# A change to a kernel

A Trainium2 kernel in raw Bass. Each change is traced through the code before it is run; then its result is given, and at the end why.

## The inputs

From the reference program:

~~~python
D_MODEL = 1024
BATCH = 1
SEQ = 256
DEPTH = 2
N_MIXERS = 2
N_GLA_LAYERS = (DEPTH + 1) // 2
N_SB_LAYERS = DEPTH // 2
D_FF = 2816
EPS = 1e-6
GLA_HEADS = 4
GLA_DK = D_MODEL // 2
GLA_DV = D_MODEL
GLA_HK = GLA_DK // GLA_HEADS
GLA_HV = GLA_DV // GLA_HEADS
GLA_GATE_RANK = 16
GLA_GATE_TAU = 16.0
GLA_CHUNK = 64
GLA_IN_COLS = GLA_DK + GLA_DK + GLA_DV + GLA_DV + GLA_GATE_RANK
SB_HEADS = 16
SB_HD = D_MODEL // SB_HEADS
SB_QBLOCK = 128
SB_IN_COLS = 3 * D_MODEL
DEPTH_2 = 1
D_MIX = D_MODEL
D_CONV = D_MIX // 2
D_ATTN = D_MIX - D_CONV
CONV_WIDTH = 3
CONV_GROUPS = 8
HEAD_DIM = 64
V_DIM = 2 * HEAD_DIM
N_HEADS = D_ATTN // V_DIM
Q_WIDTH = N_HEADS * 2 * HEAD_DIM
D_IN = 3 * D_CONV + 2 * Q_WIDTH + N_HEADS * V_DIM
Q_BLOCK = 128
N_EXPERT_GROUPS = 4
EXPERTS_PER_GROUP = 8
TOP_K = 2
D_EXPERT = D_MODEL // 2
_drawn_inputs = setup_inputs
def setup_inputs(seed=0):
    out = dict(first_inputs(seed))
    for name, value in second_inputs(seed + 1).items():
        if name != "x":
            out[name + "_2"] = value
    return out
def setup_inputs(seed=0):
    import zlib
    import numpy as np
    out = dict(_drawn_inputs(seed))
    spreads = {}
    factors = {'conv_out_g_2': 12.511,
     'q_norm_g_2': 4.094,
     'k_norm_g_2': 4.936,
     'lambda_k2_2': 3.907,
     'attn_subln_g_2': 13.408,
     'lambda_q1_2': 2.948,
     'ffn_norm_g_2': 5.352}
    for name, (base, spread) in spreads.items():
        noise = np.random.default_rng([zlib.crc32(name.encode()), seed]).standard_normal(out[name].shape)
        drawn = base * np.exp(spread * noise) if base else spread * noise
        out[name] = __import__('jax').numpy.asarray(drawn.astype(out[name].dtype))
    for name, factor in factors.items():
        out[name] = (out[name] * factor).astype(out[name].dtype)
    return out
~~~

## The kernel

This version passes the check below. Parts that the changes do not touch are left out, as marked.

~~~python
from contextlib import ExitStack
import numpy as np
import concourse.bass as bass
from concourse import mybir
F32 = mybir.dt.float32
F32R = mybir.dt.float32r
I32 = mybir.dt.int32
U32 = mybir.dt.uint32
ALU = mybir.AluOpType
ACT = mybir.ActivationFunctionType
AX = mybir.AxisListType.X
P = 128
TOKENS = 256
TT = TOKENS // P
D = 1024
KD = D // P
EPS = 1e-6
BANK = 512
# ... lines 19 to 24 left out
IN_CHUNKS = 6
# ... lines 26 to 30 left out
GLA_COLS = IN_CHUNKS * BANK + GLA_RANK
LEVELS = [64, 32, 16, 8, 4, 2, 1]
SB_HEADS, SB_HD = 16, 64
GROUP = 4
SB_GROUPS = SB_HEADS // GROUP
DA_HEADS, DA_HD, DA_V = 4, 64, 128
D_CONV = 512
CONV_W = 3
LAMBDA_INIT = 0.8 - 0.6 * float(np.exp(-0.3 * 0))
NEG = -1e30
GROUPS, PER_GROUP, EXPERTS = 4, 8, 32
# ... lines 42 to 54 left out
def build(nc, t, out):
    ctx = ExitStack()
    with ctx:
# ... lines 58 to 74 left out
        square = sb("square", [P, D])
        proj = sb("proj", [P, TT, GLA_COLS])
        stat = sb("stat", [P, 64])
        eps = sb("eps", [P, 1])
# ... lines 79 to 93 left out
        SCRATCH = 10752
        scratch = sb("scratch", [P, SCRATCH])
# ... lines 96 to 102 left out
        psum = ctx.enter_context(nc.psum_tensor("psum", [P, 8, BANK], F32))
        def banks(a, n=1):
            return psum[:, a:a + n, :].rearrange("p b n -> p (b n)")
# ... lines 106 to 113 left out
        pool_step, dve_step, act_step = sem("pool_step"), sem("dve_step"), sem("act_step")
        x_loaded, gain_loaded = [sem("x_loaded0"), sem("x_loaded1")], [sem("gain_loaded0"), sem("gain_loaded1")]
        small_loaded, mix_loaded = sem("small_loaded"), sem("mix_loaded")
# ... lines 117 to 123 left out
        in_first, in_copied = sem("in_first"), [sem("in_copied0"), sem("in_copied1")]
        g = {n: sem("gla_" + n) for n in ("rank", "rank_sb", "rankT", "rankT_sb", "z", "z_read", "ln", "qkT", "q_sb",
                                          "k_sb", "diff", "decay", "scaled", "scores", "kept", "out", "sq", "silu", "summed", "roots")}
        s = {n: sem("sb_" + n) for n in ("qkT", "qk_sb", "z", "z_sb", "ln", "sp", "sums", "arg", "exp", "w",
                                         "out", "out_sb", "even")}
        m = {n: sem("mix_" + n) for n in ("u", "zeros", "stored", "shifted", "qk", "qkT", "q_sb", "k_sb", "dots",
# ... lines 130 to 137 left out
        w_in = {"gla_in": t["gla_w_in"][0], "sb_in": t["sb_w_in"][0], "mix_in": t["w_in_2"][0]}
# ... lines 139 to 145 left out
        H_ORDER = ["n0", "n1", "gla", "n2", "n3", "n4", "sb", "n5", "n7", "mix", "n8"]
# ... lines 147 to 149 left out
        more_raw = scratch[:, SCRATCH - RING * SLOT:]
# ... lines 151 to 159 left out
        def piece_loads(sp, p, r, parts):
            slots = RING if p < MOE + RING else 2 * RING
            if p >= RING or not isinstance(r, int):
                sp.wait_ge(split, p - slots + 1 + scales_with(r, 3))
            if p == MOE + RING:
                sp.wait_ge(h_ready, 2 * H_ORDER.index("mix") + TT)
            for dst, src in parts:
                sp.dma_start(dst, src).then_inc(landed_of(p, r)[0], 16)
        def round_piece(act, p, r=0):
# ... lines 169 to 171 left out
            act.activation(high[:, p % RING, :], raw_of(p), ACT.Copy).then_inc(rounded, 1)
# ... lines 173 to 180 left out
        def gate_up_parts(p, w_gate, w_up, half, col):
            dst = raw_of(p).rearrange("p (k n) -> p k n", k=4)
            rows = slice(half * 4 * P, (half + 1) * 4 * P)
            return [(dst[:, :, i * CHUNK:(i + 1) * CHUNK],
                     w[rows, bass.ds(col, CHUNK)].rearrange("(k p) n -> p k n", p=P)) for i, w in enumerate((w_gate, w_up))]
        def down_parts(p, w_down, row):
# ... lines 187 to 195 stand in the diff
        def two_k(buf, p):
            return buf[:, p % RING, :].rearrange("p (k n) -> p k n", k=2)
        def ffn_loads(sp, i):
            b = FIRST_PIECE[f"ffn{i}"]
            w_gate, w_up, w_down = ffns[i]
            for half in range(2):
                piece_loads(sp, b + half, 0, gate_up_parts(b + half, w_gate, w_up, half, 0))
            with sp.Fori(0, N_CHUNKS - 1) as c:
                for half in range(2):
                    piece_loads(sp, b + 2 + half, c, gate_up_parts(b + 2 + half, w_gate, w_up, half, (c + 1) * CHUNK))
                piece_loads(sp, b + 4, c, down_parts(b + 4, w_down, c * CHUNK))
            last = b + FFN_PIECES - 1
            piece_loads(sp, last, 0, down_parts(last, w_down, (N_CHUNKS - 1) * CHUNK))
        def in_loads(sp, name):
# ... lines 210 to 216 stand in the diff
                piece_loads(sp, p, 0, down_parts(p, w_out[name], j * 2 * P))
        X_COUNT = {1: 0, 2: 2, 3: 4, 4: 6, 5: 8, 6: 10, 8: 14}
        Y_COUNT = {1: 0, 2: 1, 3: 2, 4: 3, 5: 4, 6: 5, 8: 6}
        def x_count(k, tt):
            if k == 7:
                return X_COUNT[6] + 2 * tt + 2
# ... lines 223 to 225 left out
        def add_y(dve, k, tt, scale, last_piece):
# ... lines 227 to 230 left out
            dve.scalar_tensor_tensor(x[:, tt, :], Y[tt], scale, x[:, tt, :], ALU.mult, ALU.add).then_inc(x_ready, 1)
        def scale_x(dve, step, k, tt):
            dve.wait_ge(roots, norm_no(k, tt) + 1)
            step(dve.reciprocal(stat[:, 4 + tt:5 + tt], stat[:, 2 + tt:3 + tt]))
# ... lines 235 to 239 left out
            dve.scalar_tensor_tensor(to[:, tt, :], x[:, tt, :], stat[:, 4 + tt:5 + tt], gain[:, k % 2, :], ALU.mult,
                                     ALU.mult).then_inc(x_ready if k == 6 else h_ready, 1)
        def norm_dve(dve, step, k, scale=1.0, last_piece=None):
            n = TURN_OF_NORM[k]
            if k:
                add_y(dve, k, 0, scale, last_piece)
            scale_x(dve, step, k, 0)
            if k:
                add_y(dve, k, 1, scale, last_piece)
# ... lines 249 to 261 left out
        def root(act, k, tt):
# ... lines 263 to 268 left out
            act.activation(square[:, :], x[:, tt, :], ACT.Square, accum_out=stat[:, tt:tt + 1]).then_inc(squares, 1)
            act.wait_ge(squares, norm_no(k, tt) + 1)
            act.activation(stat[:, 2 + tt:3 + tt], stat[:, tt:tt + 1], ACT.Sqrt, scale=1.0 / D,
                           bias=eps[:, :]).then_inc(roots, 1)
# ... lines 273 to 299 left out
        def turn_act(act, n, tt):
            for j in range(2):
                act.wait_ge(turned, 4 * n + 2 * tt + j + 1)
                act.activation(turn_bank(hT_high, tt, j), bank_of_turn(tt, j), ACT.Copy).then_inc(turn_high, 1)
# ... lines 304 to 373 left out
        def gate_dve(dve, count):
            for tt in range(TT):
                dve.wait_ge(gate_ready, count + tt + 1 - 2)
                dve.tensor_tensor(act_tok[:, tt, :], gate[:, tt, :], GU[tt][:, CHUNK:2 * CHUNK],
                                  ALU.mult).then_inc(act_ready, 1)
        def flat(buf):
            return buf[:, :, :].rearrange("p k n -> p (k n)")
        def ffn_act(act, i):
            b, done = FIRST_PIECE[f"ffn{i}"], N_CHUNKS * i
            def chunk(p, r, number, gu_used):
# ... lines 384 to 387 left out
                act.activation(flat(aT_high), TURN_A, ACT.Copy).then_inc(a_high, 1)
# ... lines 389 to 392 left out
        def ffn_dve(dve, i):
# ... lines 394 to 396 left out
                gate_dve(dve, number * 2)
                split_piece(dve, p + 1, r)
                dve.wait_ge(a_high, number)
                dve.tensor_tensor(flat(aT_low), TURN_A, flat(aT_high).bitcast(F32), ALU.subtract).then_inc(a_low, 1)
                split_piece(dve, p + 2, r)
            chunk(b + 2, 0, done + 1)
# ... lines 403 to 408 stand in the diff
                q = b + 2 * n + half
                pe.wait_ge(split, q + 1)
                for k in range(4):
                    kk, tok = 4 * half + k, slice(tt * P, (tt + 1) * P)
                    ins = product(pe, banks(2 * (n % 3) + tt), hT_high[:, kk, tok], hT_low[:, kk, tok],
                                  four_k(high, q)[:, k, :], four_k(low, q)[:, k, :], start=kk == 0, stop=kk == KD - 1)
                if tt == 1:
                    ins.then_inc(used, 1)
                elif half == 1:
                    ins.then_inc(in_first, 1)
            turn_pe(pe, turn, who, 0)
            turned_tile(pe, turn, 0)
            products(0, 0, 0)
            turn_pe(pe, turn, who, 1)
            products(0, 1, 0)
            turned_tile(pe, turn, 1)
            for half in range(2):
                products(0, half, 1)
            for n in range(1, IN_CHUNKS):
                between(n)
                if n >= 3:
                    for c in in_copied:
                        pe.wait_ge(c, done + n - 2)
                for half in range(2):
                    for tt in range(TT):
                        products(n, half, tt)
        def in_act(act, name, between=lambda n: None):
            b, done = FIRST_PIECE[name], IN_CHUNKS * IN_ORDER.index(name)
            for n in range(IN_CHUNKS):
# ... lines 438 to 444 stand in the diff
            b = FIRST_PIECE[name]
            for n in range(IN_CHUNKS):
# ... lines 447 to 453 stand in the diff
                eng.wait_ge(c, IN_CHUNKS * (IN_ORDER.index(name) + 1))
        def out_pe(pe, name, turn, who):
            b = FIRST_PIECE[name]
            def products(j, tt):
                p = b + j
                pe.wait_ge(split, p + 1)
                for k in range(2):
                    for n in range(2):
                        tok, cols = slice(tt * P, (tt + 1) * P), slice(n * BANK, (n + 1) * BANK)
# ... lines 463 to 467 left out
                elif j == OUT_PIECES - 1:
# ... lines 469 to 491 left out
        geq, gek = square[:, 0:512], square[:, 512:1024]
# ... lines 493 to 501 left out
        GATE_Z = banks(6, 2)
# ... lines 503 to 506 left out
        def gla_pe(pe):
            def between(n):
# ... lines 509 to 528 left out
                elif n in (4, 5):
                    if n == 4:
                        pe.wait_ge(g["z_read"], 2)
                    else:
                        pe.wait_ge(g["q_sb"], 1)
# ... lines 534 to 540 left out
                    ins.then_inc(g["qkT"], 1)
            in_pe(pe, "gla_in", 1, "n1", between)
            wait_proj(pe, "gla_in")
            for n, B in enumerate(STEPS):
# ... lines 545 to 547 left out
                else:
                    q, k = gq, gk
                    pe.wait_ge(g["q_sb"], 1)
                    pe.wait_ge(g["k_sb"], 1)
# ... lines 552 to 564 left out
                ins.then_inc(g["scores"], 1)
# ... lines 566 to 578 left out
        def gla_act(act, step):
            def between(n):
                if n == 0:
                    act.wait_ge(g["rank"], 1)
                    act.activation(grank, TURN_A[:, 0:TT * GLA_RANK], ACT.Copy).then_inc(g["rank_sb"], 1)
                elif n == 2:
                    act.wait_ge(g["z"], 1)
                    for hd in range(GLA_HEADS):
                        c = slice(hd * TOKENS, (hd + 1) * TOKENS)
                        ins = act.activation(gabs[:, c], GATE_Z[:, c], ACT.Abs, bias=bgk[:, hd:hd + 1])
                    ins.then_inc(g["z_read"], 1)
                    act.wait_ge(g["z_read"], 2)
                    step(act.activation(gabs, gabs, ACT.Exp, scale=-1.0))
                    act.activation(glog, gabs, ACT.Ln, bias=ones[:, 0:1]).then_inc(g["ln"], 1)
                elif n == 3:
                    act.wait_ge(g["qkT"], 1)
                    act.activation(gq, GATE_Z, ACT.Copy, scale=float(GLA_K) ** -0.5).then_inc(g["q_sb"], 1)
            in_act(act, "gla_in", between)
            round_piece(act, FIRST_PIECE["gla_out"] + 2)
            for n, B in enumerate(STEPS[1:]):
# ... lines 599 to 602 left out
                act.activation(gek, gdiff_k[n % 2], ACT.Exp, scale=-1.0 / GLA_TAU).then_inc(g["decay"], 1)
            for tt in range(TT):
                act.activation(proj[:, tt, 2048:3072], proj[:, tt, 2048:3072], ACT.Silu).then_inc(g["silu"], 1)
            act.activation(stat[:, 60:61], eps[:, :], ACT.Sqrt)
            for tt in range(TT):
# ... lines 608 to 610 left out
                act.activation(square[:, :], Y[tt], ACT.Square).then_inc(g["sq"], 1)
                act.wait_ge(g["summed"], tt + 1)
                act.activation(stat[:, 16 + 4 * tt:20 + 4 * tt], stat[:, 8 + 4 * tt:12 + 4 * tt], ACT.Sqrt, scale=1.0 / GLA_V,
                               bias=eps[:, :]).then_inc(g["roots"], 1)
# ... lines 615 to 617 left out
        def gla_dve(dve, step):
# ... lines 619 to 628 left out
            def between(n):
                if n == 1:
                    dve.wait_ge(g["rankT"], 1)
                    dve.tensor_copy(grankT[0:GLA_RANK, :], TURN_X[0:GLA_RANK, 0:TOKENS]).then_inc(g["rankT_sb"], 1)
                elif n == 2:
                    dve.wait_ge(g["z_read"], 1)
                    for hd in range(GLA_HEADS):
                        c = slice(hd * TOKENS, (hd + 1) * TOKENS)
                        ins = dve.tensor_scalar(glogsig[:, c], GATE_Z[:, c], bgk[:, hd:hd + 1], 0.0, ALU.add, ALU.min)
                    ins.then_inc(g["z_read"], 1)
                elif n == 3:
                    dve.wait_ge(g["z_read"], 2)
                    dve.wait_ge(g["ln"], 1)
                    step(dve.tensor_tensor(glogsig, glogsig, glog, ALU.subtract))
                    for hd in range(GLA_HEADS):
                        c = slice(hd * TOKENS, (hd + 1) * TOKENS)
                        ins = dve.tensor_tensor_scan(gb[:, c], ones[:, :], glogsig[:, c], 0.0, ALU.mult, ALU.add)
                    step(ins)
                elif n == 4:
                    for i in range(2):
                        dve.memset(gqs[i], 0.0)
                        ins = dve.memset(gks[i], 0.0)
                    step(ins)
                    diff(0)
                    diff(1)
                    dve.wait_ge(g["qkT"], 2)
                    dve.tensor_copy(gk, GATE_Z).then_inc(g["k_sb"], 1)
            in_dve(dve, "gla_in", between)
            split_piece(dve, FIRST_PIECE["gla_out"] + 2)
            dve.wait_ge(g["q_sb"], 1)
            dve.wait_ge(g["k_sb"], 1)
            for n, B in enumerate(STEPS[1:]):
                dve.wait_ge(g["decay"], n + 1)
                if n >= 2:
                    dve.wait_ge(g["scores"], n)
# ... lines 664 to 667 left out
                dve.tensor_tensor(pairs(gks[to], B)[:, :, 0:B], pairs(gk, B)[:, :, 0:B],
                                  gek.rearrange("p (m n) -> p m n", **w), ALU.mult).then_inc(g["scaled"], 1)
# ... lines 670 to 673 left out
            for tt in range(TT):
                sums, root, inverse = (stat[:, a + 4 * tt:a + 4 * tt + 4] for a in (8, 16, 24))
                dve.wait_ge(g["sq"], tt + 1)
                dve.tensor_reduce(sums, square[:, :].rearrange("p (a b) -> p a b", b=GLA_V), AX, ALU.add).then_inc(g["summed"], 1)
# ... lines 678 to 685 left out
                dve.tensor_tensor(h[:, tt, :], h[:, tt, :], proj[:, tt, 2048:3072], ALU.mult).then_inc(h_ready, 1)
# ... lines 687 to 689 left out
        def keep(dve, n):
            dve.wait_ge(g["scores"], n + 1)
            src = banks(2 + 2 * (n % 2), 2)
# ... lines 693 to 695 left out
            if B == P:
                dve.tensor_copy(gcross, src[:, 0:GLA_HEADS * P]).then_inc(g["kept"], 1)
# ... lines 698 to 700 left out
            dve.copy_predicated(gscore.rearrange("p (b n) -> p b n", n=P), mask,
                                src.rearrange("p (b n) -> p b n", n=P)).then_inc(g["kept"], 1)
# ... lines 703 to 713 left out
        def turn_columns(pe, dst, off, tiles, signal):
            for k in range(tiles):
                for tt in range(TT):
                    ins = pe.transpose(dst[:, k * TOKENS + tt * P:k * TOKENS + (tt + 1) * P],
                                       proj[:, tt, off + k * P:off + (k + 1) * P], ident[:, :])
            ins.then_inc(signal, 1)
        def sb_pe(pe):
            def between(n):
                if n < 2:
                    return
                for c in in_copied:
                    pe.wait_ge(c, IN_CHUNKS + n - 1)
                if n > 2:
                    pe.wait_ge(s["qk_sb"], n - 2)
                turn_columns(pe, banks(6, 2), (n - 2) * BANK, KD // 2, s["qkT"])
# ... lines 729 to 731 left out
            def dots(gr):
                if gr:
                    pe.wait_ge(s["z_sb"], gr)
                z = banks(0, 3)
                for i in (0, 2, 1, 3):
                    rows, at = slice(SB_HD * (i % 2), SB_HD * (i % 2 + 1)), (2 * gr + i // 2) * TOKENS
                    c = place(i)
                    pe.matmul(z[:, c * TOKENS:(c + 1) * TOKENS], sk_T[rows, at:at + P], sq_T[rows, at:at + TOKENS],
                              start=True, stop=True, skip_group_check=True)
                    if i >= 2:
                        if i == 3:
                            pe.wait_ge(s["even"], gr + 1)
                        for ii in (i - 2, i):
                            c, at = place(ii), (2 * gr + ii // 2) * TOKENS
                            ins = pe.matmul(z[:, GROUP * TOKENS + c * P:GROUP * TOKENS + (c + 1) * P],
                                            sk_T[rows, at + P:at + TOKENS], sq_T[rows, at + P:at + TOKENS],
                                            start=True, stop=True, skip_group_check=True)
                        if i == 2:
                            ins.then_inc(s["even"], 1)
                ins.then_inc(s["z"], 1)
# ... lines 752 to 784 left out
        def sb_act(act, step):
            def between(n):
                if n in (1, 2):
                    act.wait_ge(s["qkT"], n)
                    act.activation(sq_T[:, (n - 1) * D:n * D], banks(6, 2), ACT.Copy,
                                   scale=float(SB_HD) ** -0.5).then_inc(s["qk_sb"], 1)
            in_act(act, "sb_in", between)
            round_piece(act, FIRST_PIECE["sb_out"] + 2)
            def softplus_tail(gr):
# ... lines 794 to 799 left out
                act.activation(v, v, ACT.Ln, bias=ones[:, 0:1]).then_inc(s["ln"], 1)
# ... lines 801 to 810 left out
        def sb_dve(dve, step):
            def between(n):
                if n in (3, 4):
                    dve.wait_ge(s["qkT"], n)
                    dve.tensor_copy(sk_T[:, (n - 3) * D:(n - 2) * D], banks(6, 2)).then_inc(s["qk_sb"], 1)
            in_dve(dve, "sb_in", between)
            split_piece(dve, FIRST_PIECE["sb_out"] + 2)
            mask = strict[:, :].rearrange("p (o n) -> p o n", o=1).to_broadcast([P, GROUP, P])
            def copy_z(gr):
                dve.wait_ge(s["z"], gr + 1)
                dve.tensor_copy(sz[gr], banks(0, 3)).then_inc(s["z_sb"], 1)
            def softplus(gr):
# ... lines 823 to 825 left out
                step(dve.scalar_tensor_tensor(v, sz[gr], 0.0, v, ALU.max, ALU.add))
                dve.tensor_tensor(early(v), early(v), mask, ALU.mult)
                dve.tensor_tensor(late_part(v), late_part(v), mask, ALU.mult).then_inc(s["sp"], 1)
            def copy_out(gr):
                dve.wait_ge(s["out"], gr + 1)
                src = banks(6 + gr % 2)
                for tt in range(TT):
                    ins = dve.tensor_copy(h[:, tt, gr * TOKENS:(gr + 1) * TOKENS], src[:, tt * TOKENS:(tt + 1) * TOKENS])
# ... lines 834 to 841 left out
            for gr in range(SB_GROUPS):
                w = sz[gr]
                dve.wait_ge(s["sums"], gr + 1)
                dve.tensor_tensor(w, w, banks(3, 3), ALU.subtract).then_inc(s["arg"], 1)
                dve.wait_ge(s["exp"], gr + 1)
                for part in (early, late_part):
                    ins = dve.scalar_tensor_tensor(part(w), part(w), 1.0, mask, ALU.min, ALU.mult)
# ... lines 849 to 858 left out
        mqT, mkT = area.take(1024), area.take(1024)
# ... lines 860 to 862 left out
        maT = [area.take(3 * P) for _ in range(2)]
        shifted = [area.take(TT * D_CONV) for _ in range(2)]
        conv_w = area.take(CONV_W * D_CONV)
        conv_gain = area.take(D_CONV)
        msquare = scratch[:, 2048:4096]
        params = levels[:, :, :].rearrange("p a n -> p (a n)")
# ... lines 869 to 883 stand in the diff
                if hd >= 2:
                    pe.wait_ge(m["dots_sb"], hd - 1)
                for c in range(2):
                    rows, at, dst = slice(DA_HD * c, DA_HD * (c + 1)), hd * TOKENS, banks(2 * (hd % 2) + c)
                    pe.matmul(dst[:, 0:P], mqT[rows, at:at + P], mkT[rows, at:at + P], start=True, stop=True,
                              skip_group_check=True)
                    ins = pe.matmul(dst[:, P:3 * P], mqT[rows, at + P:at + TOKENS], mkT[rows, at:at + TOKENS],
# ... lines 891 to 905 stand in the diff
                pe.matmul(banks(6)[:, col], a[:, 0:P], v0, start=hd == 0, stop=True, skip_group_check=True)
                pe.matmul(banks(7)[:, col], a[:, P:2 * P], v0, start=hd == 0, stop=False, skip_group_check=True)
                ins = pe.matmul(banks(7)[:, col], a[:, 2 * P:], v1, start=False, stop=True, skip_group_check=True)
# ... lines 909 to 924 stand in the diff
                    for c in range(2):
                        at, col = c * 3 * P, 8 * (hd % 2) + 2 * tt + c
                        ins = act.activation(mexp[hd % 2][:, at + lo:at + hi], mdot[hd % 2][:, at + lo:at + hi], ACT.Exp,
# ... lines 928 to 974 stand in the diff
                src = psum[:, 2 * (hd % 2):2 * (hd % 2) + 2, 0:3 * P]
                dve.wait_ge(m["dots"], hd + 1)
                at = 8 * (hd % 2)
                ins = dve.tensor_tensor(v, src, mask, ALU.add)
                ins.then_inc(m["dots_sb"], 1)
                dve.wait_ge(m["dots_sb"], hd + 1)
                dve.tensor_reduce(stat[:, 32 + at:34 + at], v[:, :, 0:P], AX, ALU.max)
# ... lines 982 to 990 stand in the diff
                v = stat[:, 48 + at:52 + at].rearrange("p (a c) -> p a c", c=2)[:, :, 1]
                step(dve.tensor_scalar(v, v, params[:, 516:517], None, ALU.mult))
                if hd >= 2:
                    dve.wait_ge(m["aT"], hd - 1)
                for tt, lo, hi in ((0, 0, P), (1, P, 3 * P)):
                    n = 48 + at + 2 * tt
                    second = mexp[hd % 2][:, 3 * P + lo:3 * P + hi]
                    step(dve.tensor_scalar(second, second, stat[:, n + 1:n + 2], None, ALU.mult))
# ... lines 999 to 1019 stand in the diff
            for tt in range(TT):
                turn_dve(dve, MIX_TURN, tt)
            out_dve(dve, "mix_out")
        def mix_pool(pool, step):
            pool.wait_ge(x_ready, X_COUNT[5] + 2)
            loads = [(conv_w, t["conv_w_2"][0].rearrange("k n -> (k n)")), (conv_gain, t["conv_out_g_2"][0]),
                     (qk_gain[:, 0:64], t["q_norm_g_2"][0]), (qk_gain[:, 64:128], t["k_norm_g_2"][0]),
                     (sub_gain, t["attn_subln_g_2"][0])]
            loads += [(lam_in[:, 64 * i:64 * i + 64], t[f"lambda_{n}_2"][0]) for i, n in enumerate(("q1", "q2", "k1", "k2"))]
            for dst, src in loads:
                pool.dma_start(dst, src.partition_broadcast(P)).then_inc(mix_loaded, 16)
        def mix_conv_pool(pool, step):
            pool.wait_ge(m["u"], 1)
            pool.dma_start(conv_rows[CONV_W - 1:, :].rearrange("(a p) n -> p a n", p=P), both(XC, D_CONV)).then_inc(m["stored"], 16)
            pool.wait_ge(m["stored"], 16)
            pool.wait_ge(m["zeros"], 16)
            for i in range(2):
                pool.dma_start(by_tile(shifted[i]), conv_rows[1 - i:1 - i + TOKENS, :].rearrange("(a p) n -> p a n", p=P)
                               ).then_inc(m["shifted"], 16)
            pool.wait_ge(m["shifted"], 32)
            pool.wait_ge(mix_loaded, 9 * 16)
            def weight(i):
                return conv_w[:, i * D_CONV:(i + 1) * D_CONV].rearrange("p (o n) -> p o n", o=1).to_broadcast([P, TT, D_CONV])
            acc = both(XC, D_CONV)
            pool.tensor_tensor(acc, acc, weight(2), ALU.mult)
            pool.tensor_tensor(by_tile(shifted[0]), by_tile(shifted[0]), weight(1), ALU.mult)
# ... lines 1046 to 1051 stand in the diff
        def take(n, dt=F32):
            taken[0] += n
            assert taken[0] <= TT * GLA_COLS
            v = pa[:, taken[0] - n:taken[0]]
            return v if dt is F32 else v.bitcast(dt)
        iota = take(SLOTS)
# ... lines 1058 to 1081 left out
        ROUTE = banks(0)
        CNT = TT * (GROUPS + EXPERTS)
        SLOT_ROWS = banks(7)
# ... lines 1085 to 1087 left out
        gu_rest, gu_sum = [[scratch[:, i * D + c * BANK:i * D + (c + 1) * BANK] for c in range(2)] for i in range(2)]
        ITEM_Y = banks(6, 2)
# ... lines 1090 to 1092 left out
        def route_dve(dve, step):
# ... lines 1094 to 1098 left out
            lg = by_tile(logits)
            step(dve.tensor_copy(by_tile(group_pad)[:, :, 0:GROUPS], lg[:, :, 0:GROUPS]))
            for tt in range(TT):
                c = slice(8 * tt, 8 * tt + 8)
# ... lines 1103 to 1127 left out
            dve.tensor_tensor(gap, by_tile(top)[:, :, 1], by_tile(top)[:, :, 0], ALU.subtract).then_inc(e["gexp_in"], 1)
# ... lines 1129 to 1137 left out
            half = TT * EXPERTS
            dve.tensor_tensor(takes_any, takes[:, 0:half], takes[:, half:], ALU.add).then_inc(e["picked"], 1)
# ... lines 1140 to 1167 left out
            dve.tensor_scalar(from_slot, slot_of, float(SLOTS), None, ALU.add).then_inc(e["slots"], 1)
# ... lines 1169 to 1225 left out
        def moe_pool(pool, step):
# ... lines 1227 to 1236 left out
            def pick(i):
# ... lines 1238 to 1240 left out
                pool.tensor_scalar(from_slot, from_slot, -float(SLOTS), None, ALU.add).then_inc(e["pick_parts"], 1)
# ... lines 1242 to 1248 left out
                pool.tensor_tensor(picks, pick_by_k[:, 0:TT * SLOTS], pick_by_k[:, TT * SLOTS:], ALU.add).then_inc(e["picks"], 1)
            def spread_of(i):
                pool.tensor_scalar(own_slot, own_slot, float(SLOTS), None, ALU.add).then_inc(e["spread_parts"], 1)
# ... lines 1252 to 1258 left out
                pool.tensor_tensor(spread, spread_part[:, 0:TOKENS], spread_part[:, TOKENS:],
                                          ALU.add).then_inc(e["spreads"], 1)
# ... lines 1261 to 1358 left out
        def moe_act(act):
# ... lines 1360 to 1363 left out
            def inner_high(i):
                act.wait_ge(e["a_turned"], i + 1)
                act.activation(AT[:, :, 0:SLOTS], slots_a, ACT.Copy).then_inc(e["a_high"], 1)
            def rows_high(i):
                act.wait_ge(e["x_turned"], i + 1)
                act.activation(XT[:, :, 0:SLOTS], slots_x, ACT.Copy).then_inc(e["x_high"], 1)
            def rest(chunk, used_value):
                act.wait_ge(used, used_value)
                act.activation(gu_rest[chunk][0:SLOTS, :], GU[chunk][SLOTS:P, :], ACT.Copy).then_inc(e["gu_rest"], 1)
# ... lines 1373 to 1375 left out
            def result(used_value):
                act.wait_ge(used, used_value)
                act.activation(y_high, ITEM_Y, ACT.Copy).then_inc(e["y_high"], 1)
            round_piece(act, MOE + 2)
            act.wait_ge(e["slot_rows"], 1)
            act.activation(slot_rows, SLOT_ROWS, ACT.Copy).then_inc(e["slot_rows_sb"], 1)
# ... lines 1382 to 1408 left out
        def moe_dve(dve, step):
# ... lines 1410 to 1421 left out
            def add_rest(chunk, count):
                dve.wait_ge(e["gu_rest"], count)
                dve.tensor_tensor(gu_sum[chunk][0:SLOTS, :], GU[chunk][0:SLOTS, :], gu_rest[chunk][0:SLOTS, :],
                                  ALU.add).then_inc(e["gu_sum"], 1)
            def inner(chunk, count):
# ... lines 1427 to 1429 left out
                dve.scalar_tensor_tensor(act_tok[0:SLOTS, chunk, :], gate[0:SLOTS, chunk, :], share_slot[0:SLOTS, :],
                                         gu_sum[chunk][0:SLOTS, CHUNK:2 * CHUNK], ALU.mult, ALU.mult).then_inc(e["act"], 1)
# ... lines 1432 to 1465 left out
            for tt in range(TT):
                dve.tensor_tensor(x[:, tt, :], Y[tt], x[:, tt, :], ALU.add).then_inc(final, 1)
# ... lines 1468 to 1488 left out
        def _(pool):
            n_steps = [0]
            def step(ins):
                n_steps[0] += 1
                ins.then_inc(pool_step, 1)
                pool.wait_ge(pool_step, n_steps[0])
# ... lines 1495 to 1505 left out
            for dst, src in ((router[:, :, 0:GROUPS], t["w_router_group_2"]), (router[:, :, GROUPS:], t["w_router_expert_2"])):
                pool.dma_start(dst, src[0].rearrange("(k p) n -> p k n", p=P)).then_inc(small_loaded, 16)
            pool.memset(eps[:, :], EPS).then_inc(eps_set, 1)
# ... lines 1509 to 1539 left out
        def _(act):
            n_steps = [0]
            def step(ins):
                n_steps[0] += 1
                ins.then_inc(act_step, 1)
                act.wait_ge(act_step, n_steps[0])
# ... lines 1546 to 1552 left out
            act.activation(flat(gkw_high), flat(gkw), ACT.Copy).then_inc(small_high, 1)
# ... lines 1554 to 1569 left out
            def step(ins):
                n_steps[0] += 1
                ins.then_inc(dve_step, 1)
                dve.wait_ge(dve_step, n_steps[0])
# ... lines 1574 to 1623 left out
~~~

## The check

Each version is built for the chip and then run in the instruction-level simulator with its race detector on. The run must end, and the outputs must be finite and agree with the reference within bounds. A version can fail by a data race, a semaphore race, a deadlock, NaN or inf, wrong values, a read of memory that it has not written, or a refusal by the build. The simulator fills memory that was never written with NaN and refuses most reads of bytes that still belong to an earlier tile. The race detector takes semaphore waits and drains, with what follows from them, as order. Queue order serves between TensorE's matmuls and transposes, except in the row-tile case below; on another engine it does not order a compute instruction's write after an earlier compute instruction's read, whatever the distance. It also counts as data races, when nothing orders them, two engines on one PSUM bank and 32-partition quadrant, reads included; two matmuls from different row tiles of one tiling mode into one bank and quadrant; and two Pool instructions in which different Q7 cores both read or both write the same 16 partitions, the cores being counted from each operand's start partition. A wait on an engine's compute instruction covers its earlier compute instructions. Most reads of SBUF or PSUM bytes last written under another tensor's name are refused, padding included.

## Change 1, to the kernel above

~~~diff
--- before.py
+++ after.py
@@ -187,9 +187,9 @@
             dst = raw_of(p).rearrange("p (k n) -> p k n", k=2)
             src = w_down[bass.ds(row, 2 * P), :].rearrange("(k p) n -> p k n", p=P)
             return [(dst[:, i, :], src[:, i, :]) for i in range(2)]
-        def in_parts(p, w, half, n):
+        def in_parts(p, w, half, n, name):
             dst = raw_of(p).rearrange("p (k n) -> p k n", k=4)
-            src = w[half * 4 * P:(half + 1) * 4 * P, n * BANK:(n + 1) * BANK].rearrange("(k p) n -> p k n", p=P)
+            src = w[half * 4 * P:(half + 1) * 4 * P, columns(name, n)].rearrange("(k p) n -> p k n", p=P)
             return [(dst[:, 2 * i:2 * i + 2, :], src[:, 2 * i:2 * i + 2, :]) for i in range(2)]
         def four_k(buf, p):
             return buf[:, p % RING, :].rearrange("p (k n) -> p k n", k=4)
@@ -210,7 +210,7 @@
             for n in range(IN_CHUNKS):
                 for half in range(2):
                     p = FIRST_PIECE[name] + 2 * n + half
-                    piece_loads(sp, p, 0, in_parts(p, w_in[name], half, n))
+                    piece_loads(sp, p, 0, in_parts(p, w_in[name], half, n, name))
         def out_loads(sp, name):
             for j in range(OUT_PIECES):
                 p = FIRST_PIECE[name] + j
@@ -403,6 +403,9 @@
             with dve.Fori(0, N_CHUNKS - 1) as c:
                 chunk(b + 5, c, c + (done + 2))
         IN_ORDER = ["gla_in", "sb_in", "mix_in"]
+        def columns(name, n):
+            c = (3, 4, 0, 2, 1, 5)[n] if name == "mix_in" else n
+            return slice(c * BANK, (c + 1) * BANK)
         def in_pe(pe, name, turn, who, between=lambda n: None):
             b, done = FIRST_PIECE[name], IN_CHUNKS * IN_ORDER.index(name)
             def products(n, half, tt):
@@ -438,7 +441,7 @@
                 round_piece(act, b + 2 * n + 2)
                 round_piece(act, b + 2 * n + 3)
                 act.wait_ge(in_first, done + n + 1)
-                act.activation(proj[:, 0, n * BANK:(n + 1) * BANK], banks(2 * (n % 3)),
+                act.activation(proj[:, 0, columns(name, n)], banks(2 * (n % 3)),
                                ACT.Copy).then_inc(in_copied[0], 1)
                 between(n)
         def in_dve(dve, name, between=lambda n: None):
@@ -447,7 +450,7 @@
                 split_piece(dve, b + 2 * n + 2)
                 split_piece(dve, b + 2 * n + 3)
                 dve.wait_ge(used, b + 2 * n + 2)
-                dve.tensor_copy(proj[:, 1, n * BANK:(n + 1) * BANK], banks(2 * (n % 3) + 1)).then_inc(in_copied[1], 1)
+                dve.tensor_copy(proj[:, 1, columns(name, n)], banks(2 * (n % 3) + 1)).then_inc(in_copied[1], 1)
                 between(n)
         def wait_proj(eng, name):
             for c in in_copied:
@@ -869,15 +872,19 @@
         qk_gain, sub_gain, lam_in = params[:, 0:128], params[:, 128:256], params[:, 256:512]
         XC, BG, CG, QK, VV = 0, D_CONV, 2 * D_CONV, 3 * D_CONV, 5 * D_CONV
         QK_GROUPS = 2 * 2 * DA_HEADS
+        conv_sum, conv_root = params[:, 520:536], params[:, 536:552]
         def both(off, n):
             return proj[:, :, off:off + n]
         def by_tile(v):
             return v.rearrange("p (a n) -> p a n", a=TT)
         def mix_pe(pe):
-            in_pe(pe, "mix_in", 8, "n7")
-            pe.wait_ge(m["qk"], 1)
-            turn_columns(pe, banks(0, 2), QK, DA_HEADS, m["qkT"])
-            turn_columns(pe, banks(2, 2), QK + D_CONV, DA_HEADS, m["qkT"])
+            def between(n):
+                if n == 5:
+                    pe.wait_ge(m["qk"], 1)
+                    turn_columns(pe, banks(6, 2), QK, DA_HEADS, m["qkT"])
+            in_pe(pe, "mix_in", 8, "n7", between)
+            wait_proj(pe, "mix_in")
+            turn_columns(pe, banks(0, 2), QK + D_CONV, DA_HEADS, m["qkT"])
             pe.wait_ge(m["q_sb"], 1)
             pe.wait_ge(m["k_sb"], 1)
             def dots(hd):
@@ -891,15 +898,16 @@
                                     start=True, stop=True, skip_group_check=True)
                 ins.then_inc(m["dots"], 1)
             dots(0)
+            dots(1)
             for hd in range(DA_HEADS):
-                if hd + 1 < DA_HEADS:
-                    dots(hd + 1)
                 pe.wait_ge(m["a"], hd + 1)
                 if hd >= 2:
                     pe.wait_ge(m["aT_sb"], hd - 1)
                 for j in range(3):
                     ins = pe.transpose(banks(4 + hd % 2)[:, j * P:(j + 1) * P], ma[hd % 2][:, j * P:(j + 1) * P], ident[:, :])
                 ins.then_inc(m["aT"], 1)
+                if hd + 2 < DA_HEADS:
+                    dots(hd + 2)
                 pe.wait_ge(m["aT_sb"], hd + 1)
                 a, col = maT[hd % 2], slice(hd * DA_V, (hd + 1) * DA_V)
                 v0, v1 = (proj[:, tt, VV + hd * DA_V:VV + (hd + 1) * DA_V] for tt in range(TT))
@@ -909,16 +917,22 @@
             ins.then_inc(m["out"], 1)
             out_pe(pe, "mix_out", MIX_TURN, "mix")
         def mix_act(act, step):
-            in_act(act, "mix_in")
+            def between(n):
+                if n == 1:
+                    for c in in_copied:
+                        act.wait_ge(c, 2 * IN_CHUNKS + 2)
+                    act.activation(by_tile(msquare), both(QK, 2 * D_CONV), ACT.Square).then_inc(m["qk_sq"], 1)
+                elif n == 3:
+                    act.wait_ge(m["qk_sum"], 1)
+                    act.activation(stat[:, 0:32], stat[:, 32:64], ACT.Sqrt, scale=1.0 / DA_HD,
+                                   bias=eps[:, :]).then_inc(m["qk_root"], 1)
+                elif n == 4:
+                    act.wait_ge(m["qkT"], 1)
+                    act.activation(mqT, banks(6, 2), ACT.Copy, scale=float(DA_HD) ** -0.5).then_inc(m["q_sb"], 1)
+            in_act(act, "mix_in", between)
             round_piece(act, FIRST_PIECE["mix_out"] + 2)
-            wait_proj(act, "mix_in")
-            act.activation(by_tile(msquare), both(QK, 2 * D_CONV), ACT.Square).then_inc(m["qk_sq"], 1)
-            act.wait_ge(m["qk_sum"], 1)
-            act.activation(stat[:, 0:32], stat[:, 32:64], ACT.Sqrt, scale=1.0 / DA_HD, bias=eps[:, :]).then_inc(m["qk_root"], 1)
             act.wait_ge(m["lam"], 1)
             act.activation(params[:, 514:516], params[:, 512:514], ACT.Exp).then_inc(m["lam_exp"], 1)
-            act.wait_ge(m["qkT"], 1)
-            act.activation(mqT, banks(0, 2), ACT.Copy, scale=float(DA_HD) ** -0.5).then_inc(m["q_sb"], 1)
             def softmax(hd):
                 act.wait_ge(m["bias"], hd + 1)
                 for tt, lo, hi in ((0, 0, P), (1, P, 3 * P)):
@@ -928,47 +942,61 @@
                                              bias=stat[:, 4 + col:5 + col], accum_out=stat[:, 16 + col:17 + col])
                 ins.then_inc(m["exp"], 1)
             softmax(0)
+            softmax(1)
             for hd in range(DA_HEADS):
-                if hd + 1 < DA_HEADS:
-                    softmax(hd + 1)
                 act.wait_ge(m["aT"], hd + 1)
                 act.activation(maT[hd % 2], banks(4 + hd % 2)[:, 0:3 * P], ACT.Copy).then_inc(m["aT_sb"], 1)
-            act.wait_ge(m["conv"], 1)
+                if hd + 2 < DA_HEADS:
+                    softmax(hd + 2)
+                if hd == 1:
+                    act.wait_ge(m["conv"], 1)
+                    act.activation(both(CG, D_CONV), both(XC, D_CONV), ACT.Square).then_inc(m["sq"], 1)
+                if hd == 2:
+                    act.wait_ge(m["sum"], 1)
+                    act.activation(conv_root, conv_sum, ACT.Sqrt, scale=8.0 / D_CONV, bias=eps[:, :]).then_inc(m["root"], 1)
             act.wait_ge(m["out"], 1)
-            act.activation(by_tile(scratch[:, 2048:3072]), both(XC, D_CONV), ACT.Square)
-            act.activation(square[:, :], banks(6, 2), ACT.Square).then_inc(m["sq"], 1)
-            act.wait_ge(m["sum"], 1)
-            act.activation(stat[:, 32:48], stat[:, 0:16], ACT.Sqrt, scale=8.0 / D_CONV, bias=eps[:, :])
-            act.activation(stat[:, 48:56], stat[:, 16:24], ACT.Sqrt, scale=1.0 / DA_V, bias=eps[:, :]).then_inc(m["root"], 1)
+            for tt in range(TT):
+                act.activation(square[:, tt * D_CONV:(tt + 1) * D_CONV], banks(6 + tt), ACT.Square).then_inc(m["sq"], 1)
+                act.wait_ge(m["sum"], tt + 2)
+                act.activation(stat[:, 48 + 4 * tt:52 + 4 * tt], stat[:, 16 + 4 * tt:20 + 4 * tt], ACT.Sqrt,
+                               scale=1.0 / DA_V, bias=eps[:, :]).then_inc(m["root"], 1)
             for tt in range(TT):
                 turn_act(act, MIX_TURN, tt)
             out_act(act, "mix_out")
         def mix_dve(dve, step):
-            in_dve(dve, "mix_in")
+            def between(n):
+                if n == 2:
+                    dve.wait_ge(m["qk_sq"], 1)
+                    dve.tensor_reduce(stat[:, 32:64], msquare.rearrange("p (a n) -> p a n", n=DA_HD), AX,
+                                      ALU.add).then_inc(m["qk_sum"], 1)
+                elif n == 3:
+                    dve.wait_ge(mix_loaded, 9 * 16)
+                    dve.wait_ge(m["qk_root"], 1)
+                    step(dve.reciprocal(stat[:, 32:64], stat[:, 0:32]))
+                    gains_qk = qk_gain.rearrange("p (a o n) -> p a o n", a=2, o=1).to_broadcast([P, 2, QK_GROUPS // 2, DA_HD])
+                    for tt in range(TT):
+                        v = proj[:, tt, QK:QK + 2 * D_CONV]
+                        v3, v4 = v.rearrange("p (a n) -> p a n", n=DA_HD), v.rearrange("p (a b n) -> p a b n", a=2, n=DA_HD)
+                        r = stat[:, 32 + 16 * tt:48 + 16 * tt].rearrange("p (a o) -> p a o", o=1).to_broadcast(
+                            [P, QK_GROUPS, DA_HD])
+                        step(dve.tensor_tensor(v3, v3, r, ALU.mult))
+                        ins = dve.tensor_tensor(v4, v4, gains_qk, ALU.mult)
+                    ins.then_inc(m["qk"], 1)
+                elif n == 4:
+                    for c in in_copied:
+                        dve.wait_ge(c, 2 * IN_CHUNKS + 4)
+                    dve.tensor_tensor(both(XC, D_CONV), both(XC, D_CONV), both(CG, D_CONV), ALU.mult).then_inc(m["u"], 1)
+                    step(dve.tensor_tensor(lam_in[:, 0:128], lam_in[:, 0:128], lam_in[:, 128:256], ALU.mult))
+                    dve.tensor_reduce(params[:, 512:514], lam_in[:, 0:128].rearrange("p (a n) -> p a n", n=DA_HD), AX,
+                                      ALU.add).then_inc(m["lam"], 1)
+                    dve.tensor_scalar(sub_gain, sub_gain, 1.0 - LAMBDA_INIT, None, ALU.mult)
+            in_dve(dve, "mix_in", between)
             split_piece(dve, FIRST_PIECE["mix_out"] + 2)
-            wait_proj(dve, "mix_in")
-            dve.tensor_tensor(both(XC, D_CONV), both(XC, D_CONV), both(CG, D_CONV), ALU.mult).then_inc(m["u"], 1)
-            dve.wait_ge(m["qk_sq"], 1)
-            dve.tensor_reduce(stat[:, 32:64], msquare.rearrange("p (a n) -> p a n", n=DA_HD), AX, ALU.add).then_inc(m["qk_sum"], 1)
-            dve.wait_ge(mix_loaded, 9 * 16)
-            step(dve.tensor_tensor(lam_in[:, 0:128], lam_in[:, 0:128], lam_in[:, 128:256], ALU.mult))
-            dve.tensor_reduce(params[:, 512:514], lam_in[:, 0:128].rearrange("p (a n) -> p a n", n=DA_HD), AX,
-                              ALU.add).then_inc(m["lam"], 1)
-            dve.wait_ge(m["qk_root"], 1)
-            step(dve.reciprocal(stat[:, 32:64], stat[:, 0:32]))
-            gains_qk = qk_gain.rearrange("p (a o n) -> p a o n", a=2, o=1).to_broadcast([P, 2, QK_GROUPS // 2, DA_HD])
-            for tt in range(TT):
-                v = proj[:, tt, QK:QK + 2 * D_CONV]
-                v3, v4 = v.rearrange("p (a n) -> p a n", n=DA_HD), v.rearrange("p (a b n) -> p a b n", a=2, n=DA_HD)
-                r = stat[:, 32 + 16 * tt:48 + 16 * tt].rearrange("p (a o) -> p a o", o=1).to_broadcast([P, QK_GROUPS, DA_HD])
-                step(dve.tensor_tensor(v3, v3, r, ALU.mult))
-                ins = dve.tensor_tensor(v4, v4, gains_qk, ALU.mult)
-            ins.then_inc(m["qk"], 1)
             dve.wait_ge(m["lam_exp"], 1)
             step(dve.tensor_scalar(params[:, 516:517], params[:, 515:516], params[:, 514:515], LAMBDA_INIT, ALU.subtract,
                                    ALU.subtract))
             dve.wait_ge(m["qkT"], 2)
-            dve.tensor_copy(mkT, banks(2, 2)).then_inc(m["k_sb"], 1)
+            dve.tensor_copy(mkT, banks(0, 2)).then_inc(m["k_sb"], 1)
             mask = causal[:, :].rearrange("p (o n) -> p o n", o=1).to_broadcast([P, 2, 3 * P])
             def scores(hd):
                 v = mdot[hd % 2].rearrange("p (c n) -> p c n", c=2)
@@ -982,9 +1010,8 @@
                 step(dve.tensor_reduce(stat[:, 34 + at:36 + at], v[:, :, P:], AX, ALU.max))
                 dve.tensor_scalar(stat[:, 4 + at:8 + at], stat[:, 32 + at:36 + at], -1.0, None, ALU.mult).then_inc(m["bias"], 1)
             scores(0)
+            scores(1)
             for hd in range(DA_HEADS):
-                if hd + 1 < DA_HEADS:
-                    scores(hd + 1)
                 at = 8 * (hd % 2)
                 dve.wait_ge(m["exp"], hd + 1)
                 step(dve.reciprocal(stat[:, 48 + at:52 + at], stat[:, 16 + at:20 + at]))
@@ -999,21 +1026,31 @@
                     ins = dve.scalar_tensor_tensor(ma[hd % 2][:, lo:hi], mexp[hd % 2][:, lo:hi], stat[:, n:n + 1], second,
                                                    ALU.mult, ALU.add)
                 ins.then_inc(m["a"], 1)
-            dve.wait_ge(m["sq"], 1)
-            dve.tensor_reduce(stat[:, 0:16], scratch[:, 2048:3072].rearrange("p (a n) -> p a n", n=D_CONV // 8), AX, ALU.add)
-            dve.tensor_reduce(stat[:, 16:24], square[:, :].rearrange("p (a n) -> p a n", n=DA_V), AX,
-                              ALU.add).then_inc(m["sum"], 1)
+                if hd + 2 < DA_HEADS:
+                    scores(hd + 2)
+                if hd == 2:
+                    dve.wait_ge(m["sq"], 1)
+                    for tt in range(TT):
+                        ins = dve.tensor_reduce(conv_sum[:, 8 * tt:8 * tt + 8], proj[:, tt, CG:CG + D_CONV].rearrange(
+                            "p (a n) -> p a n", n=D_CONV // 8), AX, ALU.add)
+                    ins.then_inc(m["sum"], 1)
             dve.wait_ge(m["root"], 1)
-            step(dve.reciprocal(stat[:, 0:24], stat[:, 32:56]))
-            step(dve.tensor_scalar(stat[:, 16:24], stat[:, 16:24], 1.0 - LAMBDA_INIT, None, ALU.mult))
+            step(dve.reciprocal(conv_sum, conv_root))
             for tt in range(TT):
                 v = proj[:, tt, XC:XC + D_CONV].rearrange("p (a n) -> p a n", n=D_CONV // 8)
-                r = stat[:, 8 * tt:8 * tt + 8].rearrange("p (a o) -> p a o", o=1).to_broadcast([P, 8, D_CONV // 8])
+                r = conv_sum[:, 8 * tt:8 * tt + 8].rearrange("p (a o) -> p a o", o=1).to_broadcast([P, 8, D_CONV // 8])
                 step(dve.tensor_tensor(v, v, r, ALU.mult))
                 dve.tensor_tensor(h[:, tt, 0:D_CONV], proj[:, tt, XC:XC + D_CONV], conv_gain, ALU.mult)
+            for tt in range(TT):
+                dve.wait_ge(m["sq"], tt + 2)
+                dve.tensor_reduce(stat[:, 16 + 4 * tt:20 + 4 * tt],
+                                  square[:, tt * D_CONV:(tt + 1) * D_CONV].rearrange("p (a n) -> p a n", n=DA_V), AX,
+                                  ALU.add).then_inc(m["sum"], 1)
+                dve.wait_ge(m["root"], tt + 2)
+                step(dve.reciprocal(stat[:, 56 + 4 * tt:60 + 4 * tt], stat[:, 48 + 4 * tt:52 + 4 * tt]))
                 for hd in range(DA_HEADS):
                     c = slice(hd * DA_V, (hd + 1) * DA_V)
-                    n = 16 + 4 * tt + hd
+                    n = 56 + 4 * tt + hd
                     ins = dve.scalar_tensor_tensor(h[:, tt, D_CONV + hd * DA_V:D_CONV + (hd + 1) * DA_V],
                                                    banks(6 + tt)[:, c], stat[:, n:n + 1], sub_gain, ALU.mult, ALU.mult)
                 ins.then_inc(h_ready, 1)
@@ -1046,6 +1083,8 @@
             step(pool.tensor_tensor(by_tile(shifted[1]), by_tile(shifted[1]), weight(0), ALU.mult))
             step(pool.tensor_tensor(acc, acc, by_tile(shifted[0]), ALU.add))
             step(pool.tensor_tensor(acc, acc, by_tile(shifted[1]), ALU.add))
+            for c in in_copied:
+                pool.wait_ge(c, 2 * IN_CHUNKS + 5)
             pool.tensor_tensor(acc, acc, both(BG, D_CONV), ALU.mult).then_inc(m["conv"], 1)
         pa = proj[:, :, :].rearrange("p a n -> p (a n)")
         taken = [0]
~~~

### Trace

1. The diff, hunk by hunk:
   - `in_parts` and `in_loads` pass a name; `columns` picks the weight columns.
   - `columns("mix_in", n)` gives blocks 3, 4, 0, 2, 1, 5. `in_act` and `in_dve` store with the same slice.
   - New `conv_sum` and `conv_root` lie in `params[:, 520:552]`.
   - `mix_pe`: the Q transpose goes to banks 6-7 in `between(5)`, K to banks 0-1, and `dots` runs two heads ahead.
   - `mix_act`: norm work moves into `between(1)`, `(3)`, `(4)`; conv squares go to CG; the output squares run per tile.
   - `mix_dve`: matching moves, `sub_gain` scaled in place, and new stat columns 56:64.
   - `mix_conv_pool`: a wait of 17 on both `in_copied` before BG is read.

2. Do load and store agree? n=0,1 bring columns 1536:2560 (QK), n=2 0:512 (XC), n=3 1024:1536 (CG), n=4 512:1024 (BG), n=5 2560:3072 (VV). Weights and `proj` use the same slice, and all six blocks occur once. `columns` is a closure called only by later code. Values are unchanged.

3. First trips. `in_copied` starts the layer at 12. ACT `between(1)` waits both at 14, so both QK halves of both tiles are stored before Square. The DVE half needs `used` from PE's n=1, whose splits need pieces b+2, b+3, and DVE's n=1 splits need b+4, b+5, all rounded before ACT stops. DVE `between(2)` waits `qk_sq`. ACT `between(3)` waits `qk_sum`, already issued before DVE's n=3. DVE `between(3)` waits `qk_root`, which ACT reaches after `in_first` of n=3. No cycle.

4. Later trips. PE `between(5)` needs `qk`, made in DVE `between(3)`. PE n=4 needs splits b+8, b+9, which DVE does before that point. ACT `between(4)` waits `qkT` 1, which PE gives before n=5 products. DVE `between(4)` waits both counts at 16, the four chunks QK, QK, XC, CG. ACT's 16th comes from its n=3 copy, before its `qkT` wait. DVE n=5 splits follow ACT's later roundings, which come after its `qkT` wait and also need PE's `used`. This closes.

5. Does Pool now read BG too early? `u` is signalled at 16, while BG arrives at 17. The added loop waits `2 * IN_CHUNKS + 5` = 17 on both counters just before the BG multiply. Earlier Pool work in `mix_conv_pool` touches XC, `conv_rows`, `shifted` and `conv_w` only; the DMA of XC follows `u`.

6. Buffers. The printed takes include `mqT`, `mkT` at 0:2048; `msquare` is 2048:4096. ACT writes `mqT` early, disjoint from it. The DVE read of `msquare` increments `qk_sum`, which ACT waits before `qk_root`, and DVE waits that before any `scores` write; `mexp` writes come later still on ACT. Lines 860-862 are left out, but any buffer they lay over `msquare` is written by these later stages. The width of `levels` is left out as well; 516 is already in use, and 552 cannot be checked.

7. PSUM. Banks 6-7 at `between(5)`: `turned_tile` for both tiles precedes n=1 products, and the `sb` layer uses the same banks from n=2 on. Products 5 use banks 4-5. K goes to banks 0-1 after `wait_proj`, so the n=3 copies are done. `dots(0)` into 0-1 follows `k_sb`; `dots(1)` into 2-3, last used by n=4, is covered by `wait_proj`. The first output matmul into 6-7 follows `q_sb`. DVE copies K from banks 0-1 after `qkT` 2.

8. Head loop.
   - PE: aT(0), dots(2) (waits `dots_sb` 1), out(0); aT(1), dots(3) (waits 2), out(1); then heads 2, 3.
   - DVE: scores 0, 1; a(1), scores(2); a(2), scores(3); a(3), conv reduce, a(4).
   - ACT: softmax 0, 1; aT_sb 1, softmax(2); aT_sb 2, softmax(3), Square of XC after `conv`; aT_sb 3, wait `sum` 1; aT_sb 4.
   
   DVE at hd=2 waits `sq` 1, which ACT gives after softmax(3) and needs only scores(3), already done, and Pool. ACT's wait on `sum` 1 needs a(3) and `sq` 1. No cycle.

9. Overwrites in that loop. scores(2) writes `mdot[0]` and stat 4:8 after `exp` 1. softmax(2) writes `mexp[0]` and stat 16:20 after `bias` 3, which DVE gives after its reads for a(1). Could DVE's reciprocal at hd=2 into stat 48:52 race its own unstepped reads at hd=0? scores(2) between them waits on its own `dots_sb`, and a wait covers earlier instructions. `ma[0]` is rewritten after `aT` 1; `maT[0]` is rewritten after `aT` 3, which PE issues after out(0). The Trainium skill's TensorE page has matmuls completing in program order, so that increment covers them.

10. Conv. CG was last read by the `u` multiply; ACT writes it after `conv`, which follows `u`. DVE reads CG after `sq` 1. `conv_sum` is complete when `sum` reaches 1; its reciprocal overwrites it after `root` 1, past ACT's read. DVE scales XC after the same wait. The scale 8/512 fits groups of 64.

11. Final part. `sq` runs 1, 2, 3, `sum` 1, 2, 3, `root` 1, 2, 3; the waits are tt+2 on all three. ACT writes stat 48:56 after `out`, hence after a(4) and DVE's use of 48:52. DVE writes 56:64 after `sq` 2, which follows `out` and so a(4), covering hd=3's reads of 56:60. Stat 16:24 sums are written once the accumulators were consumed. The PSUM page of the Trainium skill warns that two engines reading one bank and quadrant collide. ACT reads bank 6 then signals; DVE reads bank 6 only after `root` 2, while ACT may read bank 7. DVE reads bank 7 after `root` 3. The two never share a bank.

12. Does ACT's Square of bank 7 meet PE's turn of tile 0, freed by the first `h_ready`? `bank_of_turn` is left out. In the passing code DVE likewise reads bank 7 after that `h_ready`, so the tile-0 turn cannot be writing bank 7 unordered there; ACT's new read is placed before that same DVE read by `root` 3.

13. Small items. `sub_gain` is scaled after `mix_loaded` 144, seen in `between(3)`, and later steps order its reads; the factor 1 - LAMBDA_INIT is thus applied once. `lam` precedes ACT's wait after `in_act`. ACT's write of stat 0:32 follows `qk_sum`, past the norm's reads. All new operands are fp32 in SBUF or read from PSUM by ACT or DVE.

14. Forecast: every count and order resolves. The riskiest new access is Pool's early read of BG, closed by the wait at `2 * IN_CHUNKS + 5`; next is the per-tile read of banks 6-7, closed by `root` at tt+2. What remains is the unseen width of `levels`. A pass is expected.

Verdict before the run: it passes the check (chance of passing: 87 in 100).

### Result

The version passed the check.

## Why change 1 passed

A near version failed with a data race:

~~~text
RaceCondition: Single-core race (core 0)
READ(proj) without proper synchronization with prior op WRITE(proj) which is Activation instruction #453, but this READ is only synchronized with Activation instructions through #452.
Prior Instruction I-1469 : ACT Activation wait:S[in_first]>=17 out=[dt.float32@proj_set+512:[[6176, 128], [1, 512]]] in=[dt.float32@psum_set+1024:[[4096, 128], [1, 512]], 0, 1, 0] func=ActivationFunctionType.Copy  update:S[in_copied0]++1
[cut]
~~~

From that version to this one:

~~~diff
--- before.py
+++ after.py
@@ -1084,4 +1084,6 @@
             step(pool.tensor_tensor(acc, acc, by_tile(shifted[0]), ALU.add))
             step(pool.tensor_tensor(acc, acc, by_tile(shifted[1]), ALU.add))
+            for c in in_copied:
+                pool.wait_ge(c, 2 * IN_CHUNKS + 5)
             pool.tensor_tensor(acc, acc, both(BG, D_CONV), ALU.mult).then_inc(m["conv"], 1)
         pa = proj[:, :, :].rearrange("p a n -> p (a n)")
~~~

The change lets Pool begin the convolution sooner. `m["u"]` used to follow `wait_proj(dve, "mix_in")`. Now DVE signals it in `between(4)` after waiting both `in_copied` counters for `2 * IN_CHUNKS + 4` = 16, which covers QK, QK, XC and CG. BG is chunk n=4 (`columns` gives block 1, columns 512:1024), so its copies bring the counters to 17. `m["u"]` does not cover ACT's copy of tile 0; it does cover DVE's copy of tile 1, which `in_dve` issues before `between(4)` on the same engine. The last Pool multiply reads `both(BG, D_CONV)`; the added loop waits both counters for `2 * IN_CHUNKS + 5` = 17 just before it.

The near version lacks only that loop. Its message names an ACT write of `proj` at offset 512 from psum offset 1024 (bank 2), with `in_first` >= 17. That is `in_act` at n=4: 12 + 4 + 1 = 17, `banks(2 * (4 % 3))`. The read is covered only through Activation instruction #452, and the write is #453. The printed part of the message does not show the reader; in the printed code of the mix layer only Pool's BG multiply reads those columns, and the added loop stands directly before it.

The deciding rule comes from the code and the message: a wait on an `in_copied` counter covers, of that engine's copies, only those counted up to its value; a later copy is covered by a higher count or by a signal from a later compute instruction or drain of the same engine. DVE's tile 1 copy was already covered, since `m["u"]` comes from a later DVE instruction; the message names the ACT one, and the wait on `in_copied[0]` is the one that was missing. The run shows the race in the checker; wrong values on a chip were not run.

The trace in hindsight. The forecast was right. Step 5 decided it: BG arrives at 17, `m["u"]` is given at 16, and the added loop closes the gap. Step 6 placed `mqT` and `mkT` "at 0:2048" although the start of `area` is left out, and it rested on unseen lines for other buffers and for the width of `levels`. Step 12 rested on the left-out `bank_of_turn` and on the passing code's order. The pass settles, for the checker, the doubts about those buffers, the 552 columns and the bank 7 read.

To carry over. When a consumer's start signal is moved ahead of the wait for all chunks, list every chunk the consumer later reads and check, for each engine that writes it, that the write is covered before that read, by a counter value awaited or by a signal from a later compute instruction or drain of the same engine.
